# A change to a kernel

A Trainium2 kernel in raw Bass. Each change is traced through the code before it is run; then its result is given, and at the end why.

## The inputs

From the reference program:

~~~python
D_MODEL = 1024
BATCH = 1
SEQ = 1024
DEPTH = 2
DEC_BATCH = 8
DEC_SEQ = 4
PAST_LEN = 8192
PAGE_SIZE = 128
MIX_WIDTH = D_MODEL
MLA_DIM = MIX_WIDTH // 2
RWKV_DIM = MIX_WIDTH // 4
CONV_DIM = MIX_WIDTH - MLA_DIM - RWKV_DIM
MLA_HEADS = 8
MLA_V_DIM = MLA_DIM // MLA_HEADS
MLA_NOPE_DIM = 64
MLA_ROPE_DIM = 32
MLA_Q_RANK = 192
MLA_KV_RANK = 128
ROPE_THETA = 10000.0
ATTN_SCALE = (MLA_NOPE_DIM + MLA_ROPE_DIM) ** -0.5
Q_BLOCK = 128
RWKV_HEAD_DIM = 64
RWKV_HEADS = RWKV_DIM // RWKV_HEAD_DIM
DECAY_LORA = 64
ICLR_LORA = 64
GATE_LORA = 128
GN_EPS = 64e-5
CONV_WIDTH = 3
MLA_PROJ = MLA_Q_RANK + MLA_KV_RANK + MLA_ROPE_DIM
RWKV_PROJ = 3 * RWKV_DIM + DECAY_LORA + ICLR_LORA + GATE_LORA
CONV_PROJ = 3 * CONV_DIM
IN_COLS = MLA_PROJ + RWKV_PROJ + CONV_PROJ
N_GROUPS = 4
EXPERTS_PER_GROUP = 8
N_EXPERTS = N_GROUPS * EXPERTS_PER_GROUP
TOP_K = 2
EXPERT_FF = 256
MOE_BLOCK = 128
ALPHA = (2 * DEPTH) ** 0.25
BETA = (8 * DEPTH) ** -0.25
LN_EPS = 1e-5
RMS_EPS = 1e-6
~~~

The reference program's inputs, by name, type and shape:

~~~text
x_prompt: float32 [1, 1024, 1024]
x_sample: float32 [8, 4, 1024]
cache_ckv: float32 [2, 640, 128, 128]
cache_krope: float32 [2, 640, 128, 32]
state_wkv: float32 [2, 8, 4, 64, 64]
state_shift: float32 [2, 8, 1024]
state_conv: float32 [2, 8, 2, 256]
page_table: int32 [8, 64]
ln_in_g: float32 [1024]
ln_in_b: float32 [1024]
w_in: float32 [2, 1024, 2144]
g_qn: float32 [2, 192]
w_uq: float32 [2, 192, 8, 96]
g_kvn: float32 [2, 128]
w_uk: float32 [2, 128, 8, 64]
w_uv: float32 [2, 128, 8, 64]
mu_shift: float32 [2, 1024]
w0: float32 [2, 256]
w_decay: float32 [2, 64, 256]
a0: float32 [2, 256]
w_iclr: float32 [2, 64, 256]
w_gate_out: float32 [2, 128, 256]
k_k: float32 [2, 256]
k_a: float32 [2, 256]
r_k: float32 [2, 4, 64]
lnx_g: float32 [2, 256]
lnx_b: float32 [2, 256]
conv_w: float32 [2, 3, 256]
w_out: float32 [2, 1024, 1024]
ln1_g: float32 [2, 1024]
ln1_b: float32 [2, 1024]
w_group_router: float32 [2, 1024, 4]
b_group_router: float32 [2, 4]
w_expert_router: float32 [2, 1024, 32]
b_expert_router: float32 [2, 32]
w_exp_gate: float32 [2, 32, 1024, 256]
w_exp_up: float32 [2, 32, 1024, 256]
w_exp_down: float32 [2, 32, 256, 1024]
ln2_g: float32 [2, 1024]
ln2_b: float32 [2, 1024]
~~~

## The kernel

This version passes the check below. Parts that the changes do not touch are left out, as marked.

~~~python
from contextlib import ExitStack
import math
import numpy as np
import concourse.bass as bass
from concourse import mybir
F32 = mybir.dt.float32
I32 = mybir.dt.int32
ACT = mybir.ActivationFunctionType
ALU = mybir.AluOpType
AX = mybir.AxisListType
ds = bass.ds
L, D, P = 2, 1024, 128
SEQ, NB, NT = 1024, 8, 4
NPT = SEQ // P
# ... lines 15 to 131 left out
        self.sem, self.count, self.made = sem, {}, 0
# ... lines 133 to 136 left out
    def at(self, stage, step):
        return self.count[stage, step]
# ... lines 139 to 160 left out
DVE_S0 = ("2ssx 1sq1 1rr1 2sg 2kk 1sq2 1rr2 1off1 1off2 1off3 1wt 2rows 1vm 1u0 1um 2kkx 2logs 1y 1st0 1hnx 1conv 1z 1yn 2qn 2qr 2kk2 2rkv 2kn 2gramD 2gram23 2sq0 "
# ... lines 162 to 165 left out
DVE_SEAM = ("1off2 2sg 2ssx 2kk 1off3 1z 2rows 1wt 1u0 1st0 1conv 1u1 1st1 1y 2kkx 2logs 2qr 2kk2 2rkv").split()
# ... lines 167 to 171 left out
def plan(T):
    heads, three = range(NH), range(3)
    T["dve"].plan("init", ["zero", "idx"])
    for l in range(L + 1):
# ... lines 176 to 227 left out
        for i in range(NPT + 1):
            if i:
                two = i > 4
                pts = [[f"pt{h}.0"] + ([f"pt{h}.1"] if two else []) for h in heads]
                if i == NPT:
                    T["pe_b"].plan(("att", l, i - 1), ["s0"])
                    T["pe_b"].plan(("satt", l, i - 1), PE_SATT[-1:])
                T["pe_b"].plan(("att", l, i - 1), ["s0", "s1"][i == NPT:] + sum([pts[h] + ([f"s{h + 2}"] if h + 2 < NH else []) + ([f"pv{h // 2}"] if h % 2 else [])
# ... lines 236 to 240 left out
                T["act_b"].plan(("att", l, i - 1), begun + sum([([f"p{h + 1}"] if h + 1 < NH else []) + pts[h] for h in range(3, NH)], []) + ["R"])
                T["dve_b"].plan(("att", l, i - 1), [f"s{h}" for h in heads] + ["rden", "a"])
            if i < NPT:
                T["pe_b"].plan(("satt", l, i), PE_SATT if i + 1 < NPT else PE_SATT[:-1])
                T["act_b"].plan(("satt", l, i), ACT_SATT)
                T["dve_b"].plan(("satt", l, i), DVE_SATT)
# ... lines 247 to 273 left out
def build(nc, a, o, scratch):
    with ExitStack() as ctx:
        def sem(name):
            return ctx.enter_context(nc.semaphore(name))
        T = {n: Track(sem(n + "_done")) for n in "pe act dve pool pe_a act_a dve_a pool_a pe_b act_b dve_b pe_s act_s dve_s".split()}
        plan(T)
        pe_m, act_m, dve_m, pool_m, pe_a, act_a, dve_a, pool_a, pe_b, act_b, dve_b, pe_s, act_s, dve_s = T.values()
# ... lines 281 to 284 left out
        lnr_in, state_in, w_mix_in, window_in = (sem(n) for n in ("lnr_in", "state_in", "w_mix_in", "window_in"))
        w_in_s = [sem(f"w_in_s{j}") for j in range(5)]
        pd_out, pm_out = [sem(f"pd_out{u}") for u in four], [sem(f"pm_out{u}") for u in range(2)]
        xs_in, cv_in, row_in, rows_out, st_out = (sem(n) for n in ("xs_in", "cv_in", "row_in", "rows_out", "st_out"))
# ... lines 289 to 300 left out
        carry, xss, cvss, shp, cvs = sb("carry", [P, 16]), sb("xss", [P, 8, WS]), sb("cvss", [P, 6, WS]), sb("shp", [P, 8, WS]), sb("cvs", [P, 96])
# ... lines 302 to 405 left out
        def _(sp):
            def load_layer(l):
                if l:
# ... lines 409 to 412 left out
                    sp.wait_ge(dve_b.sem, dve_b.at(("att", l - 1, NPT - 1), "a"))
# ... lines 414 to 469 left out
            def load_conv(l, i):
                if i:
                    sp.wait_ge(dve_a.sem, dve_a.at(("a", l, i - 1), "conv"))
# ... lines 473 to 481 left out
            def begin_output(l):
# ... lines 483 to 486 left out
                for k in (0, 2, 4, 5):
                    load_w_out(l, k)
                sp.wait_ge(dve_a.sem, dve_a.at(("a", l, NPT - 1), "conv"))
                sp.dma_start(o["cv_p"][l], cvp[:, :, P:P + LEAD]).then_inc(cvp_out, 16)
                sp.wait_ge(pe_a.sem, pe_a.at(("a", l, NPT - 1), "st1"))
                sp.wait_ge(dve_a.sem, dve_a.at(("a", l, NPT - 1), "y"))
                for k in (3, 6, 7):
                    load_w_out(l, k)
                sp.wait_ge(cvp_out, 16 * (l + 1))
                load_w_out(l, 1)
                sp.dma_start(o["wkv_p"][l], ST[:].rearrange("p f v -> p (f v)")).then_inc(st_out, 16)
                sp.dma_start(o["sh_p"][l], carry[:, 8:16]).then_inc(st_out, 16)
            def load_w_out(l, k):
                sp.dma_start(w_out[:, k, :], a["w_out"][l][:, D * k:D * k + D]).then_inc(w_out_s[OUT_PLACE[k]], 16)
            def store_mixC(l, i):
                W = WS if i == NPT else P
                sp.wait_ge(act_a.sem, act_a.at(("a", l, i), "mixT"))
                sp.wait_ge(dve_a.sem, dve_a.at(("a", l, i), "conv"))
                sp.dma_start(mixed(i)[:, 4:8, :W], mixC[:, :, :W]).then_inc(mixC_out, 16)
            def store_mixA(l, i):
                sp.wait_ge(dve_b.sem, dve_b.at(("att", l, i), "a"))
                sp.dma_start(mixed(i)[:, 0:4, :], mixA[:]).then_inc(mixA_out, 16)
            def load_gu(l, e):
                sp.dma_start(wB[e % B_SLOTS][:, 0:4096], a["w_gu"][l * NE + e]).then_inc(guB_in[e % B_SLOTS], 16)
            def load_dn(l, e):
                sp.dma_start(wB[e % B_SLOTS][:, 4096:SLOT], a["w_dn"][l * NE + e]).then_inc(dnB_in[e % B_SLOTS], 16)
            def first_experts(l):
                sp.wait_ge(pe_b.sem, pe_b.at(("att", l, NPT - 1), "R"))
                sp.wait_ge(act_b.sem, act_b.at(("att", l, NPT - 1), "R"))
                sp.wait_ge(dve_b.sem, dve_b.at(("att", l, NPT - 1), "a"))
                sp.wait_ge(mixA_out, 16 * NPT * (l + 1))
                for e in three:
                    load_gu(l, e)
                    load_dn(l, e)
                sp.wait_ge(pe_m.sem, pe_m.at(("out", l, TILES - 1), "q1"))
                load_gu(l, 3)
                load_dn(l, 3)
                sp.wait_ge(pe_m.sem, pe_m.at(("lg", l, TILES - 1), "lg"))
                sp.wait_ge(x_out, 16 * TILES * (l + 1))
                load_gu(l, 4)
                load_dn(l, 4)
            def later_experts(l):
                for e in range(B_SLOTS, NE):
                    sp.wait_ge(pe_m.sem, pe_m.at(("moe", l), f"gu{e - B_SLOTS}"))
                    load_gu(l, e)
                    sp.wait_ge(pe_m.sem, pe_m.at(("moe", l), f"dn{e - B_SLOTS}"))
                    load_dn(l, e)
                    if e == 16 and l + 1 < L:
                        load_state(l + 1)
            sp.dma_start(cst[:], a["cst"]).then_inc(consts_in, 16)
            sp.dma_start(flat(pidx), a["pidx"]).then_inc(consts_in, 16)
            for l in range(L):
                if l == 0:
                    load_norm(0)
                    load_state(0)
                    load_w_in(0)
                    load_layer(0)
                for t in four:
                    store_rows_in(l, t)
                for f in range(NF):
                    store_feature(l, 0, f)
                if l == 0:
                    sp.wait_ge(dve_m.sem, dve_m.at("init", "zero"))
                    for q in range(2):
                        sp.dma_start(mixd[NPT][:, 512 * q:512 * q + 512], stage[4][:]).then_inc(zero_out, 16)
                    sp.dma_start(pd.rearrange("(f p) t -> p f t", p=P)[:, :, 0:LEAD], stage[4][:, 0:NF * LEAD].rearrange("p (f t) -> p f t", f=NF)).then_inc(zero_out, 16)
                for f in range(NF):
                    store_feature(l, 1, f)
                for t in range(4, TILES):
                    store_rows_in(l, t)
                if l == 0:
                    sp.wait_ge(zero_out, 48)
                load_tile(l, NPT)
                sp.dma_start(wukT, a["wukT"][l]).then_inc(window_in, 16)
                sp.dma_start(window[:], a["window"]).then_inc(window_in, 16)
                sp.dma_start(stS, a["stS"][l].rearrange("p (b f v) -> p b f v", b=NB, f=2)).then_inc(window_in, 16)
                for i in [NPT] + list(range(NPT)):
                    store_cache(l, i)
                    if i == NPT:
                        load_tile(l, 0)
# ... lines 567 to 581 stand in the diff
                sp.wait_ge(mixC_out, 16 * TILES * (l + 1))
                sp.wait_ge(pe_b.sem, pe_b.at(("satt", l, NB - 1), "v3"))
                sp.dma_start(lnr1[:], a["ln1"][l:l + 1].to_broadcast([P, 2 * D])).then_inc(ln1_in, 16)
                sp.dma_start(flat(wr), a["wr"][l]).then_inc(ln1_in, 16)
                for n, i in enumerate(OUT_ORDER):
                    u = n % 3
                    if n >= 3:
                        sp.wait_ge(pe_m.sem, pe_m.at(("out", l, n - 3), "q1"))
                    if n == 3:
                        sp.wait_ge(act_s.sem, act_s.at(("sfin", l), "a"))
                        sp.dma_start(mixed(NPT)[:, 0:4, :WS], mixAs[:]).then_inc(mixS_out, 16)
                    if i == NPT - 1:
                        store_mixA(l, NPT - 1)
                        sp.wait_ge(mixA_out, 16 * NPT * (l + 1))
                    if i == NPT:
                        sp.wait_ge(mixS_out, 16 * (l + 1))
                    if n == 1:
                        sp.wait_ge(st_out, 80 * (l + 1))
                    if n:
                        sp.dma_start(o_mixT[u][:], mixd[i]).then_inc(mixT_in[u], 16)
                    if n >= 3:
                        sp.wait_ge(dve_m.sem, dve_m.at(("out", l, n - 3), "x"))
                    sp.dma_start(o_h[u][:], y_dram[i * P:i * P + P]).then_inc(hx_in[u], 16)
                sp.dma_start(rcst[:], a["rcst"]).then_inc(rcst_in, 16)
                first_experts(l)
                later_experts(l)
                load_norm(l + 1)
                if l + 1 < L:
                    load_w_in(l + 1)
                    load_layer(l + 1)
            for u in three:
                sp.wait_ge(y_out[u], 16 * 3 * (L + 1))
            sp.wait_ge(rows_out, 32 * TILES * L)
            sp.wait_ge(st_out, 80 * L)
            sp.wait_ge(cvp_out, 16 * L)
        @block.gpsimd
        def _(pool):
            def rsqrt(x, shape):
                mh = cst[:shape[0], C_MH:C_MH + 1]
                return pool.tensor_tensor(x, x, mh.to_broadcast(shape), ALU.pow)
            def ln_root(stage):
                pool.wait_ge(dve_m.sem, dve_m.at(stage, "v"))
                rsqrt(lnt[:, stage[2] % 2, 2:3], [P, 1]).then_inc(pool_m.sem, pool_m.mark(stage, "rstd"))
            def row_root(l, i):
                W = WS if i == NPT else P
                k = ("a", l, i)
                pool.wait_ge(dve_a.sem, dve_a.at(k, "ssx"))
                rsqrt(ss[:W, 2:4], [W, 2]).then_inc(pool_a.sem, pool_a.mark(k, "rstd"))
            def key_root(l, i):
                W = WS if i == NPT else P
                k = ("a", l, i)
                pool.wait_ge(dve_a.sem, dve_a.at(k, "kkx"))
                rsqrt(gn[:W, 0:4], [W, 4]).then_inc(pool_a.sem, pool_a.mark(k, "kkn"))
            def head_root(l, i):
                W = WS if i == NPT else P
                k = ("a", l, i)
                pool.wait_ge(dve_a.sem, dve_a.at(k, "hnx"))
                rsqrt(gn[:W, 8:12], [W, 4]).then_inc(pool_a.sem, pool_a.mark(k, "hn"))
            def pages(l, b, g):
                u = g
                pool.indirect_dma_start(flat(ckvr[u]), None, a["cache_ckv"],
                                        bass.IndirectOffsetOnAxis(ap=pidx[:, l, 4 * b + g:4 * b + g + 1], axis=0)).then_inc(ckv_in[u], 16)
            def ropes(l, b, g):
                pool.indirect_dma_start(krr[g % 2][:], None, a["cache_kr"],
                                        bass.IndirectOffsetOnAxis(ap=pidx[:, l, 4 * b + g:4 * b + g + 1], axis=0)).then_inc(kr_in[g % 2], 16)
            def first_pages(l, b):
                for g in three:
                    if b:
                        pool.wait_ge(pe_b.sem, pe_b.at(("satt", l, b - 1), f"v{g}"))
                    pages(l, b, g)
                    if g < 2:
                        if b:
                            pool.wait_ge(dve_b.sem, dve_b.at(("satt", l, b - 1), f"r{g + 2}"))
                        ropes(l, b, g)
            def later_pages(l, b):
                k = ("satt", l, b)
                if b:
                    pool.wait_ge(pe_b.sem, pe_b.at(("att", l, b - 1), f"pt7.{int(b > 4)}"))
                pages(l, b, 3)
                pool.wait_ge(dve_b.sem, dve_b.at(k, "r0"))
                ropes(l, b, 2)
                pool.wait_ge(dve_b.sem, dve_b.at(k, "r1"))
# ... lines 664 to 727 left out
        def _(pe):
# ... lines 729 to 812 left out
            class Tile:
# ... lines 814 to 849 left out
                def mlaT(self):
# ... lines 851 to 855 left out
                    elif self.seam:
                        pe.wait_ge(dve_b.sem, dve_b.at(("satt", self.l, self.i - 1), "s3"))
# ... lines 858 to 1062 left out
                        y2 = Q[0][:WS, 64 * h:64 * h + 64]
                        mm(y2, gB[:WS, h, :WS], uu[:WS, 64 * h:64 * h + 64], True, False)
                        m = mm(y2, gK[:WS, h, :WS], tokm[:WS, f, s:s + 64], False, True)
                    self.done(m, "y2")
                def st_sample(self):
                    pe.wait_ge(dve_a.sem, dve_a.at(self.k, "um"))
                    self.done(self.state_part(2, um, False), "st0")
                def mixT(self):
                    W = self.W
                    pe.wait_ge(dve_a.sem, dve_a.at(self.k, "yn"))
                    last = self.i + 1 == NPT
                    if not last and not self.sample:
                        pe.wait_ge(act_b.sem, act_b.at(("att", self.l, self.i), f"pt5.{int(self.i >= 4)}"))
                    out = K[2] if last else Q[2]
                    for f in range(2):
                        m = tr(out[:, f * P:f * P + W], mix[:W, f * P:f * P + P], W)
                    self.done(m, "mixT")
            class Att:
                def __init__(self, l, i):
                    self.l, self.i, self.k, self.nk = l, i, ("att", l, i), i + 1
                def done(self, m, step):
                    m.then_inc(pe_b.sem, pe_b.mark(self.k, step))
                def s(self, h):
                    keys = self.nk * P
                    if h == 0:
                        pe.wait_ge(act_a.sem, act_a.at(("a", self.l, self.i), "kn"))
                        if self.i == 0:
                            pe.wait_ge(dve_a.sem, dve_a.at(("a", self.l, 0), "kn"))
                        pe.wait_ge(act_a.sem, act_a.at(("a", self.l, self.i), "qrT"))
                        if self.i + 1 < NPT:
                            pe.wait_ge(act_a.sem, act_a.at(("a", self.l, self.i + 1), "mlaT"))
                    if self.nk > 4 and h:
                        pe.wait_ge(dve_b.sem, dve_b.at(self.k, f"s{h - 1}"))
                    elif h >= 2:
                        pe.wait_ge(dve_b.sem, dve_b.at(self.k, f"s{h - 2}"))
                    for at in range(0, keys, 512):
                        n = min(512, keys - at)
                        dst = Q[at // 512 if self.nk > 4 else h % 2]
                        m = mm(dst[:, :n], qcat[self.i % 2][:, h, :], kcat[:, h, at:at + n], True, True)
                    self.done(m, f"s{h}")
                def pt(self, h, half):
                    if half and self.nk <= 4:
                        return
                    if half:
                        pe.wait_ge(act_b.sem, act_b.at(self.k, f"pt{h}.0"))
                    else:
                        pe.wait_ge(act_b.sem, act_b.at(self.k, f"p{h}"))
                        if h == 6 and self.i + 1 < NPT:
                            pe.wait_ge(act_a.sem, act_a.at(("a", self.l, self.i), "mixT"))
                        elif h:
                            pe.wait_ge(act_b.sem, act_b.at(self.k, f"pt{h - 1}.{int(self.nk > 4)}"))
                    for k in range(4 * half, min(self.nk, 4 * half + 4)):
                        m = tr(Q[2][:, k % 4 * P:k % 4 * P + P], S_sb[h % 2][:, k * P:k * P + P])
                    self.done(m, f"pt{h}.{half}")
                def pv(self, p):
                    if p == 0:
                        pe.wait_ge(dve_b.sem, dve_b.at(("satt", self.l, self.i), "o3"))
                    pe.wait_ge(act_b.sem, act_b.at(self.k, f"pt{2 * p + 1}.{int(self.nk > 4)}"))
                    for k in range(self.nk):
                        for a_ in range(2):
                            h = 2 * p + a_
                            m = mm(Q[3][64 * a_:64 * a_ + 64, p * P:p * P + P], vrow[:, k, 64 * h:64 * h + 64], PT[:, a_, k, :], k == 0, k == self.nk - 1)
                    self.done(m, f"pv{p}")
                def R(self):
                    pe.wait_ge(dve_b.sem, dve_b.at(self.k, "rden"))
                    for h in range(NH):
                        s = 64 * (h % 2)
                        m = mm(Q[0][s:s + 64, h // 2 * P:h // 2 * P + P], rden[:, h:h + 1].to_broadcast([P, 64]), ident, True, True)
                    self.done(m, "R")
            class Sample:
                def __init__(self, l, b):
                    self.l, self.b, self.k = l, b, ("satt", l, b)
                    self.n = l * NB + b
                def done(self, m, step):
                    m.then_inc(pe_b.sem, pe_b.mark(self.k, step))
                def keys(self, g):
                    gg, c = g // 4, g % 2
                    if g % 4 == 0:
                        pe.wait_ge(ckv_in[gg], 16 * (self.n + 1))
                    if g >= 2:
# ... lines 1143 to 1150 stand in the diff
                def scores(self, h):
                    gg, c = h // 2, h % 2
                    pe.wait_ge(act_b.sem, act_b.at(self.k, f"k{2 * h + 1}"))
                    if c == 0:
                        pe.wait_ge(dve_b.sem, dve_b.at(self.k, f"r{gg}"))
                        if gg:
                            pe.wait_ge(dve_b.sem, dve_b.at(self.k, f"s{gg - 1}"))
                        mm(Q[0], qrbd[:, self.b, :], krT4[gg % 2][:], True, False)
                    keys = kT[c][:].rearrange("p (v k) -> p v k", v=8)
                    for i in range(4):
                        r = slice(32 * i, 32 * i + 32)
                        m = mm(Q[0][r, 256 * c:256 * c + 256], qcurs[:, self.b, :], keys[:, :, r], False, True)
                    if c:
                        self.done(m, f"s{gg}")
                def both(self, h):
                    self.keys(2 * h)
                    self.keys(2 * h + 1)
                    if h:
                        self.scores(h - 1)
                def v(self, g):
                    out = Q[3][:, 256:384]
                    pe.wait_ge(dve_b.sem, dve_b.at(self.k, f"T{g}"))
                    if g:
                        pe.wait_ge(dve_b.sem, dve_b.at(self.k, f"o{g - 1}"))
                    for v in range(16):
                        r = slice(32 * (v % 4), 32 * (v % 4) + 32)
                        m = mm(out[r], pST[g % 2][:, 32 * v:32 * v + 32], ckvr[g][:, v, :], v < 4, v >= (12 if g else 13))
                    if g == 0:
                        m = mm(out[0:32], pnT[:], kvRs[:], False, True)
                    self.done(m, f"v{g}")
            class Nothing:
                def __init__(self, l):
                    self.att = Att(l, NPT - 1)
                def lora(self):
                    pass
                def mlaT(self):
                    pass
                def gate(self):
                    pass
                def kks(self):
                    pass
                def q(self):
                    pe.wait_ge(dve_b.sem, dve_b.at(("satt", self.att.l, NB - 1), "s3"))
                    self.att.s(0)
            def seam(y, b):
                y.lora()
                b.v(2)
                y.mlaT()
                y.gate()
                y.kks()
                y.q()
                b.v(3)
            def sample_tile(l):
                x = Tile(l, NPT)
                x.lora()
                x.mlaT()
                x.kks()
                x.q()
                x.kkb()
                x.qlat()
                x.qrT()
                x.tokm()
                x.gramD()
                x.gram23()
                x.new()
                x.sq(0)
                x.gram4()
                x.rr(0)
                x.sq(1)
                x.rr(1)
                x.sq(2)
                x.rr(2)
                x.off1()
                x.off2()
                x.mv()
                x.off3()
                x.wt()
            def first_slot(l):
                y, x, z, b = Tile(l, NPT), Tile(l, 0), Tile(l, 1), Sample(l, 0)
                y.u_sample()
# ... lines 1231 to 1368 left out
            def last_slot(l, w, t):
# ... lines 1370 to 1376 left out
                pe.wait_ge(dve_b.sem, dve_b.at(("satt", l, NB - 1), "o3"))
# ... lines 1378 to 1482 left out
        def _(act):
# ... lines 1484 to 1702 left out
            class Att:
                def __init__(self, l, i):
                    self.l, self.i, self.k, self.nk = l, i, ("att", l, i), i + 1
                def done(self, m, step):
                    m.then_inc(act_b.sem, act_b.mark(self.k, step))
                def p(self, h):
                    keys = self.nk * P
                    act.wait_ge(dve_b.sem, dve_b.at(self.k, f"s{h}"))
# ... lines 1711 to 1721 left out
            class Sample:
# ... lines 1723 to 1729 left out
                def exp(self, g):
                    b, p = self.b, pS[g % 2]
                    act.wait_ge(dve_b.sem, dve_b.at(self.k, f"m{g}"))
# ... lines 1733 to 1949 left out
        def _(dve):
# ... lines 1951 to 2042 left out
            class Tile:
# ... lines 2044 to 2265 left out
                def conv_sample(self):
# ... lines 2267 to 2284 left out
                    self.done(tt(mixC[:, 2:4, :W], cvy[:, :, :W], cvss[:, 0:2], ALU.mult), "conv")
# ... lines 2286 to 2291 left out
                def conv_rest(self):
# ... lines 2293 to 2300 left out
                    self.done(tt(mixC[:, 2:4], cvy, cvx[:, 0:2, LEAD:], ALU.mult), "conv")
# ... lines 2302 to 2345 left out
            class Att:
                def __init__(self, l, i):
                    self.l, self.i, self.k, self.nk = l, i, ("att", l, i), i + 1
                def s(self, h):
# ... lines 2350 to 2356 left out
                    dve.tensor_scalar(negm[:, h:h + 1], m8[:, h:h + 1], -SCALE, None, ALU.mult).then_inc(dve_b.sem, dve_b.mark(self.k, f"s{h}"))
                def rden(self):
                    dve.wait_ge(act_b.sem, act_b.at(self.k, f"p{NH - 1}"))
                    dve.reciprocal(rden[:], den[:]).then_inc(dve_b.sem, dve_b.mark(self.k, "rden"))
                def a(self):
                    dve.wait_ge(act_b.sem, act_b.at(self.k, "R"))
                    dve.wait_ge(mixA_out, 16 * (self.l * NPT + self.i))
                    tt(mixA[:].rearrange("p f t -> p (f t)"), Q[3], R_sb, ALU.mult).then_inc(dve_b.sem, dve_b.mark(self.k, "a"))
            class Sample:
                def __init__(self, l, b):
                    self.l, self.b, self.k = l, b, ("satt", l, b)
                def ropes(self, g):
# ... lines 2369 to 2373 left out
                    dve.transpose(krT4[g % 2][:], krr[g % 2][:]).then_inc(dve_b.sem, dve_b.mark(self.k, f"r{g}"))
                def s(self, g):
# ... lines 2376 to 2380 left out
                    dve.tensor_tensor_reduce(pS[g % 2], Q[0], window[:, 0:512], 1.0, LOW, ALU.add, ALU.max, smg[:, g, 0:1])\
                        .then_inc(dve_b.sem, dve_b.mark(self.k, f"s{g}"))
                def max(self, g):
# ... lines 2384 to 2394 left out
                    m.then_inc(dve_b.sem, dve_b.mark(self.k, f"m{g}"))
                def turned(self, g):
# ... lines 2397 to 2403 left out
                    dve.transpose(pST[g % 2], pS[g % 2]).then_inc(dve_b.sem, dve_b.mark(self.k, f"T{g}"))
                def o(self, g):
# ... lines 2406 to 2415 left out
                    m.then_inc(dve_b.sem, dve_b.mark(self.k, f"o{g}"))
# ... lines 2417 to 2907 left out
~~~

## The check

Each version is built for the chip and then run in the instruction-level simulator with its race detector on. The run must end, and the outputs must be finite and agree with the reference within bounds. A version can fail by a data race, a semaphore race, a deadlock, NaN or inf, wrong values, a read of memory that it has not written, or a refusal by the build. The simulator fills memory that was never written with NaN and refuses most reads of bytes that still belong to an earlier tile. The race detector takes semaphore waits and drains, with what follows from them, as order. Queue order serves between TensorE's matmuls and transposes, except in the row-tile case below; on another engine it does not order a compute instruction's write after an earlier compute instruction's read, whatever the distance. It also counts as data races, when nothing orders them, two engines on one PSUM bank and 32-partition quadrant, reads included; two matmuls from different row tiles of one tiling mode into one bank and quadrant; and two Pool instructions in which different Q7 cores both read or both write the same 16 partitions, the cores being counted from each operand's start partition. A wait on an engine's compute instruction covers its earlier compute instructions. Most reads of SBUF or PSUM bytes last written under another tensor's name are refused, padding included.

## Change 1, to the kernel above

~~~diff
--- before.py
+++ after.py
@@ -567,15 +567,18 @@
                         load_conv(l, 0)
                     elif i + 1 < NPT:
                         load_tile(l, i + 1)
+                    if i < NPT:
+                        store_mixC(l, i - 1 if i else NPT)
                     if 0 < i < NPT:
                         store_mixA(l, i - 1)
                     if i + 1 < NPT:
                         load_conv(l, i + 1)
                     if i == NPT - 1:
                         begin_output(l)
-                    store_mixC(l, i)
+                        store_mixC(l, i)
                     if i == NPT:
                         sp.wait_ge(dve_a.sem, dve_a.at(("a", l, NPT), "st0"))
+                        sp.wait_ge(dve_a.sem, dve_a.at(("a", l, NPT), "conv"))
                         sp.dma_start(o["sh_s"][l], shp[:].rearrange("p f t -> p (f t)")).then_inc(st_out, 16)
                         sp.dma_start(o["wkv_s"][l].rearrange("p (b f v) -> p b f v", b=NB, f=2), stS).then_inc(st_out, 16)
                         sp.dma_start(o["cv_s"][l], cvs[:]).then_inc(st_out, 16)
@@ -1143,8 +1146,6 @@
                         pe.wait_ge(act_b.sem, act_b.at(self.k, f"k{g - 2}"))
                     elif self.b == 0:
                         pe.wait_ge(act_a.sem, act_a.at(("a", self.l, NPT), "mixT"))
-                    else:
-                        pe.wait_ge(dve_b.sem, dve_b.at(("att", self.l, self.b - 1), "a"))
                     for j in range(4):
                         m = tr(Q[1 + c][:, P * j:P * j + P], ckvr[gg][:, 4 * (g % 4) + j, :])
                     self.done(m, f"k{g}")
~~~

### Trace

1. Hunks, in diff order.
 - Hunk 1a: in the `[NPT] + list(range(NPT))` loop of SP, `store_mixC(l, i - 1 if i else NPT)` now runs for i < NPT, before `store_mixA` and `load_conv(l, i + 1)`. It touches `mixC`, `mixd` and `mixC_out`.
 - Hunk 1b: `store_mixC(l, i)` after `begin_output` runs only at i = 7.
 - Hunk 1c: at i = NPT, a wait on `dve_a` "conv" of the sample tile is added before the `shp`, `stS` and `cvs` stores.
 - Hunk 2: PE `keys` for g = 0, 1 and b > 0 loses its wait on `dve_b` ("att", b-1) "a". It touches Q[1] and Q[2], and transitively whatever follows on PE and ACT.

2. Count of stores. Trip NPT: none. Trip 0: store NPT. Trip 1: store 0. Trip 4: store 3. Trip 7: store 6, then after `begin_output` store 7. That is nine stores, in the old order NPT, 0 to 7, each adding 16. `sp.wait_ge(mixC_out, 16 * TILES * (l + 1))` needs 144 in layer 0 and gets 9 x 16 = 144. The tile belonging to each count is unchanged.

3. Can the later store deadlock SP? mixC is one buffer, so conv(i) must follow store i-1, which is issued in trip i. `load_conv(l, i + 1)` waits on conv(i) and now comes after store i-1, so that wait is satisfiable. At i = 7 `begin_output` waits on conv(7), and store 6 precedes it. At i = 0, `load_conv(l, 1)` waits on conv(0), and the NPT store precedes it. Had the store of i-1 been placed after these waits, the loop would lock; it is not.

4. Do `store_cache(l, i)` or `load_tile(l, i + 1)`, which now precede store i-1, need conv(i)? Their waits are left out. `DVE_SEAM` lists `2sg` and `2ssx` of the next tile ahead of `1conv`, so DVE does the next tile's first steps, which should need `load_tile(l, i + 1)`, before conv(i). Where a `load_tile(l, i + 1)` follows, a dependence of either call on conv(i) would already be a cycle in the passing code. `1conv` of tile i-1 needs store i-2, issued in trip i-1. No cycle is seen.

5. Which SP order was lost? `store_cache(l, i)` and `load_tile(l, i + 1)` no longer follow SP's wait on ACT mixT(i-1). They still follow conv(i-1): for i >= 1 through `load_conv(l, i)`, and for i = 0 through the wait added in 1c. Their own waits are left out. The `w_out` loads in `begin_output` still follow mixT(6) through store 6.

6. Sample outputs: `cvs` and `shp` were earlier read after conv, mixT and st0. Conv and st0 remain. The mixT wait goes, but the printed PE mixT only reads `mix` after "yn" and fills mixed columns. The writers of `shp` are left out. st_out stays at five DMAs, 80 per layer.

7. mixC contents: store i-1 waits both mixT(i-1) and conv(i-1), and rewriting must wait on the same mixC_out count. Delaying the DMA only lengthens that wait.

8. Hunk 2, Q[1] and Q[2]. Keys 0 of b = 1 writes Q[1]; the last reader was DVE s7 of att 0. The old wait on "a" needed ACT "R", hence PE R, so PE R stands before these keys in PE order. PE R waits "rden", which waits ACT p7, itself behind DVE s7. For b = 5 to 7, nk > 4 and Q[0], Q[1] both hold scores; the same chain covers the reader.
 Q[2] is read by ACT pt7. `pv(3)` waits for `pt7`, and pv3 must precede R because "a" reads Q[3] on ACT "R" alone. Tile mixT in Q[2] is read before PE pt6, by its `act_a` mixT wait. Both banks close.

9. Q[3] is still being read by DVE "a" while keys run, in a different bank. The next PE write there is `v(0)`, which waits T0; the `dve_b` plan puts att(b-1) before satt(b), so T0 covers "a". Q[0]: ACT's R read precedes k1 on `act_b`, and `scores(0)` waits k1 and r0. r0 is also behind "a". Closed.

10. SBUF: could ACT's k copies into `kT` overtake DVE "a" reading `R_sb`? The copy no longer inherits "a". For that read it matters only if `R_sb` shares bytes with `kT`. Both declarations are left out, and `R_sb` is used like a view. `ckvr[3]` is refilled after PE pt7 alone, without "a", so `R_sb` is not there in the passing code. `kT` remains unseen; no printed line shows sharing.

11. Weighing: the counts, the SP order and all four Q banks close on printed lines. The riskiest new access is keys 0 writing Q[1] without "a", closed by PE R's wait on "rden". What stays open is hidden aliasing of `R_sb` and the hidden waits in `load_tile`. The forecast is that the version passes.

Verdict before the run: it passes the check (chance of passing: 73 in 100).

### Result

The version passed the check. It also gave the right result on a Trainium2 chip.

## Why change 1 passed

A near version failed with a data race:

~~~text
RaceCondition: Single-core race (core 0)
WRITE(cvs) without proper synchronization with prior op READ(cvs) that updates st_out to 48, but this WRITE only waited on st_out >= 0. The prior op is SDMA packets on HWDGE queue of SP (qSPDynamicHW) engines 0,1,2,3,4,5,6,7,8,9,10,11,12,13,14,15 (#71 on engine 0).
Prior Instruction I-178 :  SP DMACopy out=[dt.float32@out_cv_s_set:[[96, 128], [1, 96]]] in=[dt.float32@cvs_set:[[96, 128], [1, 96]]] queue=qSPDynamicHW mode=Copy oob_is_err=True cce_op=AluOpType.bypass single_packet=False ant_dge_precooked=True  update:S[st_out]+=16
[cut]
~~~

From that version to this one:

~~~diff
--- before.py
+++ after.py
@@ -579,4 +579,5 @@
                     if i == NPT:
                         sp.wait_ge(dve_a.sem, dve_a.at(("a", l, NPT), "st0"))
+                        sp.wait_ge(dve_a.sem, dve_a.at(("a", l, NPT), "conv"))
                         sp.dma_start(o["sh_s"][l], shp[:].rearrange("p f t -> p (f t)")).then_inc(st_out, 16)
                         sp.dma_start(o["wkv_s"][l].rearrange("p (b f v) -> p b f v", b=NB, f=2), stS).then_inc(st_out, 16)
~~~

The easiest break was in the sample trip. `store_mixC(l, NPT)` used to run just before the three sample stores, and it carries `sp.wait_ge(dve_a.sem, dve_a.at(("a", l, i), "conv"))` for i = NPT. The change moves that store to trip 0, so the wait leaves with it. The wait on "st0" does not replace it. The added line `sp.wait_ge(dve_a.sem, dve_a.at(("a", l, NPT), "conv"))` restores the order before `sp.dma_start(o["cv_s"][l], cvs[:])`.

The near version lacks only that line. Its message names the read of `cvs` by the DMA that brings st_out to 48, the third of three increments of 16, against a write of `cvs` that waited for st_out >= 0. The writer is cut from the message; likely it is the Vector work of `conv_sample`. The message and the stated race rule decide this: waits must order the two accesses.

For `keys`, the removed wait on "a" leaves PE `R` ahead in PE's work, and `R` waits for "rden", which waits for ACT p7. That covers the score readers of Q[1]. The reader of Q[2], ACT pt7, is covered by the wait in `pv(3)`, which by inference stands before `R`. "a" itself reads Q[3], which `v(0)` enters only after T0. The removal of that wait alone was not run.

The trace in hindsight. The forecast was right. Step 6 decided the matter the near run exposes: "Conv and st0 remain". Step 11 instead ranked `keys` writing Q[1] as the riskiest access, though steps 8 and 9 closed that bank chain soundly. Steps 4, 5 and 10 rested on left-out lines: the waits in `load_tile` and `store_cache`, and whether `R_sb` shares bytes with `kT`. Step 7 took the rewrite wait of `mixC`, and step 8 the place of pv3 before `R`, by inference. The pass settles these doubts for the checker; for the chip there is one right result.

To carry over. When a helper that holds waits is moved to a later trip, list the statements that stood behind it and check that each still has the wait it needs, here the `cvs` store and the sample tile's "conv".
